# A change to a kernel

A Trainium2 kernel in raw Bass. Each change is traced through the code before it is run; then its result is given, and at the end why.

## The inputs

From the reference program:

~~~python
D_MODEL = 1024
BATCH = 1
SEQ = 256
DEPTH = 2
GRID_W = 64
CTX_LEN = 256
HEAD_DIM = 64
N_HEADS_TOTAL = D_MODEL // HEAD_DIM
A_HEADS = N_HEADS_TOTAL // 2
A_KV_HEADS = A_HEADS // 4
A_REP = A_HEADS // A_KV_HEADS
B_HEADS = N_HEADS_TOTAL // 4
C_HEADS = N_HEADS_TOTAL // 4
DIFF_DIM = HEAD_DIM // 2
WIN_H_MAX = 8
WIN_W = 16
Q_BLOCK = 128
FFN_DIM = ((8 * D_MODEL // 3 + 127) // 128) * 128
ROPE_THETA = 10000.0
EPS = 1e-6
IN_SIZES = (A_HEADS * HEAD_DIM, A_KV_HEADS * HEAD_DIM, A_KV_HEADS * HEAD_DIM,
            B_HEADS * HEAD_DIM, B_HEADS * HEAD_DIM, B_HEADS * HEAD_DIM,
            C_HEADS * HEAD_DIM, C_HEADS * HEAD_DIM, C_HEADS * HEAD_DIM)
IN_COLS = A_HEADS * HEAD_DIM + 2 * A_KV_HEADS * HEAD_DIM + 3 * B_HEADS * HEAD_DIM + 3 * C_HEADS * HEAD_DIM
N_META = 16
BLOCK = 128
N_PAD = BLOCK - N_META
FOX_HEADS = 8
FOX_HEAD_DIM = D_MODEL // 16
FOX_WIDTH = FOX_HEADS * FOX_HEAD_DIM
GLA_HEADS = 4
GLA_WIDTH = D_MODEL // 2
GLA_DK = GLA_DV // 2
def setup_inputs(seed=0):
    out = dict(first_inputs(seed))
    for name, value in second_inputs(seed + 1).items():
        if name != "x":
            out[name + "_2"] = value
    return out
def setup_inputs(seed=0):
    import zlib
    import numpy as np
    out = dict(_drawn_inputs(seed))
    spreads = {}
    factors = {'g_norm1': 8.0,
     'gq_a': 8.0,
     'gk_a': 8.0,
     'gq_b': 8.0,
     'gk_b': 8.0,
     'rpb_b': 8.0,
     'gq_c': 8.0,
     'gk_c': 8.0,
     'lambda_q1': 6.446,
     'lambda_k1': 5.477,
     'lambda_q2': 5.983,
     'lambda_k2': 3.208,
     'g_subln': 22.815,
     'g_norm2': 5.505,
     'conv_b': 5.971,
     'g_gla_out_2': 95.966,
     'g_post_ffn1_2': 24.032,
     'g_pre_ffn2_2': 22.549,
     'g_post_ffn2_2': 45.577,
     'w_alpha_up_2': 4.149,
     'b_alpha_2': 8.0,
     'b_f_2': 64.0,
     'g_pre_ffn1_2': 8.0,
     'g_pre_mix_2': 8.0,
     'g_post_mix_2': 26.657}
    for name, (base, spread) in spreads.items():
        noise = np.random.default_rng([zlib.crc32(name.encode()), seed]).standard_normal(out[name].shape)
        drawn = base * np.exp(spread * noise) if base else spread * noise
        out[name] = __import__('jax').numpy.asarray(drawn.astype(out[name].dtype))
    for name, factor in factors.items():
        out[name] = (out[name] * factor).astype(out[name].dtype)
    return out
~~~

## The kernel

This version passes the check below. Parts that the changes do not touch are left out, as marked.

~~~python
import math
from contextlib import ExitStack
import numpy as np
import concourse.bass as bass
from concourse import mybir
F32 = mybir.dt.float32
F32R = mybir.dt.float32r
I32 = mybir.dt.int32
ALU = mybir.AluOpType
ACT = mybir.ActivationFunctionType
AX = mybir.AxisListType
P = 128
# ... lines 13 to 15 left out
TX = 256
TC = 256
T1 = TX + TC
NMETA = 16
T2 = NMETA + TX
T2P = 384
EPS = 1e-6
NEG = -1e30
RING = 4
CH = KT * P
# ... lines 26 to 29 left out
DOWN_PARTS = (8, 8, 6)
# ... lines 31 to 38 left out
def vector_rows():
    at, n = {("c", 0): 0, ("c_ctx", 0): 8}, 16
# ... lines 41 to 66 left out
        self.name, self.source, self.n, self.tiles, self.n0, self.g0 = name, source, n, tiles, n0, g0
def plan():
# ... lines 69 to 83 left out
        if sum(n for _, _, n, _ in spec[:i]) % 2:
            spec.insert(i - 2, spec.pop(i + 2))
    stages, n0, g0 = {}, 0, 0
    for name, source, n, tiles in spec:
        stages[name] = Stage(name, source, n, tiles, n0, g0)
        n0 += n
        g0 += tiles
# ... lines 91 to 98 left out
class Unit:
    def __init__(self, rows, maps, nk, kts, qt, obank, ocol, sums, last):
        self.rows, self.maps, self.nk, self.kts = rows, maps, nk, kts
        self.qt, self.obank, self.ocol, self.sums, self.last = qt, obank, ocol, sums, last
        self.m0 = self.pairs = 0
def build_program(nc, io):
# ... lines 105 to 107 left out
    with ctx:
        top = [0]
        def sb(name, shape, dtype=F32, at=None):
            size = 4 * int(np.prod(shape[1:]))
            size = -(-size // 32) * 32
            if at is None:
                at = top[0]
                top[0] += size
            return nc.alloc_sbuf_tensor_at(name, [P] + list(shape[1:]), dtype, offset=base + at)
        slab_bytes = 212832
        slab = ctx.enter_context(nc.sbuf_tensor("slab", [P, slab_bytes // 4], F32))
        base = nc.sbuf_base - slab_bytes if nc.sbuf_base >= slab_bytes else 0
        xT = sb("xT", [P, KT, T1])
        hH = sb("hH", [P, KT, T1], F32R)
        hL = sb("hL", [P, KT, T1], F32R)
        raw = sb("raw", [P, RING, CH])
        wh = sb("wh", [P, RING, CH], F32R)
# ... lines 125 to 130 stand in the diff
        amod = sb("amod", [P, 2, KT, 2])
        qgain = sb("qgain", [P, 8])
        lam = sb("lam", [P, 8])
        silu32 = sb("silu32", [P, KT, 2])
        ada_sum = sb("ada_sum", [P, NADA, 2])
        nmax = sb("nmax", [P, 2])
# ... lines 137 to 139 left out
        arena = top[0]
        actH = sb("actH", [P, FT, T1], F32R)
        actL = sb("actL", [P, FT, T1], F32R)
        ffn_top = top[0]
        conv = sb("conv", [P, 2, 2, T1])
        act32 = sb("act32", [P, 2, T1])
        first_top = top[0]
        top[0] = arena
        nsq = sb("nsq", [P, KT, T1])
        nh32 = sb("nh32", [P, KT, T1])
        nrstd = sb("nrstd", [P, 2, T1])
        top[0] = arena
        rows_in = sb("rows_in", [P, n_rows // P, P])
        top[0] = arena
        qk = sb("qk", [P, 13, T1])
        ka_swap = sb("ka_swap", [P, T1])
        v_tok = sb("v_tok", [P, 4, 640])
        bias_b = sb("bias_b", [P, 2, 4, TX])
# ... lines 158 to 168 stand in the diff
        top[0] = ada_at
        ada_raw = sb("ada_raw", [P, ADA_RING, CH])
        ada_rows = sb("ada_rows", [P, 2, 4 * P])
        attn_top = max(attn_top, top[0])
        shared_top = max(first_top, attn_top)
        assert shared_top <= slab_bytes, shared_top
        top[0] = arena
# ... lines 176 to 181 left out
        keep = top[0]
# ... lines 183 to 185 left out
        norm2_top = top[0]
        top[0] = keep
# ... lines 188 to 193 left out
        mix_top = top[0]
        top[0] = arena
        sel8 = sb("sel8", [P, 8])
        causal = sb("causal", [P, P])
        cum8 = sb("cum8", [P, T2])
        wal = sb("wal", [P, 2, P])
        fox_lo = top[0]
        nsel8 = sb("nsel8", [P, 8, P])
        probs2 = sb("probs2", [P, 4, T2])
# ... lines 203 to 208 stand in the diff
        cb = sb("cb", [P, 2, T2])
        dec = sb("dec", [P, 2, 2, T2])
# ... lines 211 to 216 stand in the diff
        edge = sb("edge", [P, 4, 2, P])
        att = sb("att", [P, 2, 4, P])
        attx = sb("attx", [P, 2, 4, P])
        attx1 = sb("attx1", [P, 2, 2, P])
        assert top[0] <= fox_hi
        top[0] = mix_hi
        assert top[0] <= arena + 2 * 4 * FT * T2, (top[0], arena + 2 * 4 * FT * T2)
        top[0] = max(mix_top, norm2_top, shared_top)
        assert top[0] <= slab_bytes, top[0]
        ps = ctx.enter_context(nc.psum_tensor("ps", [P, 8, BANK], F32))
        def sem(name):
            return ctx.enter_context(nc.semaphore(name))
# ... lines 229 to 238 left out
        tables_loaded = sem("tables_loaded")
# ... lines 240 to 243 left out
        mix_tables = sem("mix_tables")
# ... lines 245 to 260 left out
        sub_root = sem("sub_root")
        x_tile = sem("x_tile")
        t_ready = sem("t_ready")
        hh_ready = sem("hh_ready")
        h_ready = sem("h_ready")
        x_ready = sem("x_ready")
# ... lines 267 to 272 stand in the diff
        roped = sem("roped")
        swap_ready = sem("swap_ready")
        bias_ready = sem("bias_ready")
        s_ready = sem("s_ready")
        max_ready = sem("max_ready")
        probs_ready = sem("probs_ready")
# ... lines 279 to 301 left out
        cum_ready = sem("cum_ready")
# ... lines 303 to 349 left out
        def segments(n):
            if n.T == T1:
                return ((0, TX, 0), (TX, TC, 1))
            return ((0, n.T, 0),)
        def first_units(l):
            units = []
            for qt in range(4 if l == 0 else 2):
                nk, k0 = (T1, 0) if qt < 2 else (TC, TX)
                for h in range(16):
                    maps = []
                    if h < 8:
                        g, p0 = h // 4, (h % 2) * 64
                        k = qk[p0:p0 + 64, 8, :] if g == h % 2 else ka_swap[p0:p0 + 64, :]
                        maps = [(qk[p0:p0 + 64, h // 2, qt * P:(qt + 1) * P], k[:, k0:k0 + nk], [])]
                        v0 = g * 64
                    elif h < 12:
                        hb = h - 8
                        p0 = (hb % 2) * 64
                        extra = [(ident[:], bias_b[:, qt, hb, :], 0, TX)] if qt < 2 else []
                        maps = [(qk[p0:p0 + 64, 4 + hb // 2, qt * P:(qt + 1) * P],
                                 qk[p0:p0 + 64, 9 + hb // 2, k0:k0 + nk], extra)]
                        v0 = P + hb * 64
                    else:
                        hc = h - 12
                        for m in range(2):
                            p0 = (hc % 2) * 64 + 32 * m
                            maps.append((qk[p0:p0 + 32, 6 + hc // 2, qt * P:(qt + 1) * P],
                                         qk[p0:p0 + 32, 11 + hc // 2, k0:k0 + nk], []))
                        v0 = 384 + hc * 64
                    kts = [(kt * P, P, v_tok[:, (k0 // P) + kt, v0:v0 + 64]) for kt in range(nk // P)]
                    sums = [h] if h < 12 else [12 + 2 * (h - 12), 13 + 2 * (h - 12)]
                    units.append(Unit(rows=P, maps=maps, nk=nk, kts=kts, qt=qt, obank=h // 8, ocol=(h % 8) * 64,
                                      sums=sums, last=h == 15))
            return units
        def fox_units():
            units = []
            for qt, (q0, m) in enumerate(FOX_TILES):
# ... lines 387 to 394 stand in the diff
                                      last=h == 7))
            return units
        class Attention:
            pass
        attentions, bases = {}, dict(units=0, maps=0, pairs=0, tiles=0, normed=0)
        for key in (("a", 0), ("a", 1), ("f", 0), ("f", 1)):
# ... lines 401 to 404 left out
            a.u0, a.m0, a.c0, a.t0, a.n0 = (bases[k] for k in ("units", "maps", "pairs", "tiles", "normed"))
# ... lines 406 to 412 left out
            tiles = 4 if (a.first and key[1] == 0) else 2 if a.first else 3
            a.tiles = tiles
# ... lines 415 to 417 left out
            bases["tiles"] += tiles
            bases["normed"] += tiles if a.first else 0
            a.probs, a.probsT, a.o_tok = (probs, probsT, o_tok) if a.first else (probs2, probsT2, o_tok2)
            a.ends = [i for i, u in enumerate(a.units) if u.last]
# ... lines 422 to 426 left out
        def head_tiles(l):
            tq = T1 if l == 0 else TX
            return ([(8, 1, 0, 0, T1), (9, 3, 0, None, T1), (10, 3, 0, None, T1), (11, 5, 1, 1, T1), (12, 5, 1, 1, T1)]
                    + [(t, 0, 0, 0, tq) for t in range(4)] + [(4, 2, 0, None, tq), (5, 2, 0, None, tq)]
                    + [(6, 4, 1, 1, tq), (7, 4, 1, 1, tq)])
        N_HEADT = 13
        ropes_before = [0]
        for t in head_tiles(0):
            ropes_before.append(ropes_before[-1] + (t[3] is not None))
        N_ROPE = ropes_before[-1]
# ... lines 437 to 450 left out
        for qt, e in enumerate(a.ends):
            first = a.ends[qt - 1] + FINAL2 + 2 if qt else 2
            for i in range(ADA_GROUPS // len(a.ends)):
                at = first + 3 * i
# ... lines 455 to 463 left out
        def _(sp):
# ... lines 465 to 472 left out
            for st in stages.values():
# ... lines 474 to 476 left out
                for s in steps(sp, st.n, 12 if down else RING, peel=st.name == "out0"):
                    slot = (st.n0 + s.k) % RING
                    sp.wait_ge(l_split, st.n0 + s.j + 1)
                    if down:
                        part = s.k % 3
                        size = DOWN_PARTS[part] * P
                        src = w[bass.ds(s.over(0, 3), 1), :, part * CH:part * CH + size].rearrange("o p c -> (o p) c")
                    else:
                        size = CH
                        src = w[bass.ds(s.j + first, 1)].rearrange("o p c -> (o p) c")
                    sp.dma_start(raw[:, slot, 0:size], src).then_inc(raw_loaded[slot], 16)
                    if st.name == "out0" and s.j == RING - 1:
                        sp.wait_ge(roped, N_ROPE)
                        sp.wait_ge(head_n, N_HEADT)
                        sp.wait_ge(head_ss, N_HEADT)
# ... lines 492 to 496 left out
        def _(pool):
            pool.dma_start(ident[:], io["ident"]).then_inc(tables_loaded, 16)
            pool.dma_start(xT[:, :, 0:TX], io["xT"].rearrange("(k p) t -> p k t", p=P)).then_inc(x_loaded, 16)
            pool.dma_start(xT[:, :, TX:T1], io["ctxT"].rearrange("(k p) t -> p k t", p=P)).then_inc(x_loaded, 16)
            for l in range(2):
                pool.wait_ge(h_ready, 8 * (2 * l + 1))
                pool.dma_start(rope[:], io["rope"]).then_inc(attn_tables, 16)
                pool.dma_start(blocks[:], io["blocks"]).then_inc(attn_tables, 16)
# ... lines 505 to 512 left out
            for l in range(2):
                pool.wait_ge(y_ready, y_tiles[f"down1_{l}"] + 8)
                for dst, name in ((sel8[0:8], "sel8"), (nsel8[0:8], "nsel8"), (causal[:], "causal"), (lmask[:], "lmask"),
                                  (wal[32:48], "wal%d" % l)):
                    src = io["w_alpha"][l].rearrange("r (t c) -> r t c", c=P) if name.startswith("wal") else io[name]
                    pool.dma_start(dst, src).then_inc(mix_tables, 16)
        @block.tensor
        def _(pe):
# ... lines 521 to 582 left out
            def norm(n):
                pe.wait_ge(sum_ready, n.idx + 1)
                pe.matmul(ps[:, 5, 0:n.T], ones[:], n.nrstd[:, 0, 0:n.T], start=True, stop=True).then_inc(ss_ready, 1)
            def attention(a):
# ... lines 587 to 632 left out
                for i in range(n + FINAL2 + 1):
                    if i < n:
                        scores(a.units[i])
                    if a is attentions["a", 0]:
# ... lines 637 to 654 left out
                    for qt, e in enumerate(a.ends):
# ... lines 656 to 659 left out
            pe.wait_ge(tables_loaded, 16)
            pe.wait_ge(consts_set, 1)
            for g in range(n_rows // P):
                last = pe.transpose(ps[:, g // 4, (g % 4) * P:(g % 4 + 1) * P], rows_in[:, g, :], ident[:])
            last.then_inc(cols_psum, 1)
            for l in range(2):
                pe.wait_ge(lam_prod, l + 1)
# ... lines 667 to 674 stand in the diff
                        g = 2 * s.i + par
# ... lines 676 to 681 stand in the diff
                feature_major(S[f"q{l}"], tq, n=n)
                feature_major(S[f"k{l}"], T1)
# ... lines 684 to 704 stand in the diff
                pe.wait_ge(swap_ready, l + 1)
                pe.wait_ge(bias_ready, l + 1)
                pe.wait_ge(qkv_ready, QKV1 * (l + 1))
                a = attentions["a", l]
                attention(a)
                pe.wait_ge(ol_ready, a.t0 + a.tiles)
                feature_major(S[f"out{l}"], tq)
                n = norms["n2", l]
                norm(n)
# ... lines 714 to 717 left out
            for l in range(2):
                def ffn(which):
                    n = norms[f"pre_ffn{which}", l]
                    norm(n)
                    up, dn = f"up{which}_{l}", f"down{which}_{l}"
# ... lines 723 to 725 left out
                    norm(norms[f"post_ffn{which}", l])
                ffn(1)
                n = norms["pre_mix", l]
                norm(n)
                for i, st in enumerate(mix_stages(l)):
                    if st.name[1] == "v":
                        token_major(st, [t0 for t0, _ in (FOX_TILES if st.name[0] == "f" else GLA_CHUNKS)])
                    else:
                        feature_major(st, T2, n=None if i else n)
                pe.wait_ge(mix_tables, 16 * 5 * (l + 1))
# ... lines 736 to 739 left out
                pe.wait_ge(cum_ready, l + 1)
# ... lines 741 to 743 left out
                pe.wait_ge(ol_ready, a.t0 + a.tiles)
                pe.wait_ge(oh_ready, a.t0 + a.tiles)
# ... lines 746 to 811 left out
        def _(act):
            links = [0]
            def link(ins):
                links[0] += 1
                ins.then_inc(act_chain, 1)
                act.wait_ge(act_chain, links[0])
            def split(st, s, ahead=AHEAD):
                base = st.n0 + ahead
# ... lines 820 to 822 left out
                act.wait_ge(raw_loaded[slot], s.over(base, RING) * 16 + 16)
                act.wait_ge(chunk_used, base + s.j + 1)
                act.activation(wh[:, slot, :], raw[:, slot, :], ACT.Copy).then_inc(h_split, 1)
            def wait_tile(st, s, last=None):
                act.wait_ge(chunk_used, RING + st.n0 + (s.j if last is None else last) + 1)
            def norm(n):
                T = n.T
                for k in range(KT):
                    if n.follows:
                        act.wait_ge(x_tile, 8 * (post_before[n.idx] - 1) + k + 1)
                    act.activation(n.nsq[:, k, 0:T], n.src[:, k, 0:T], ACT.Square, scale=D ** -0.5).then_inc(sq_ready, 1)
                act.activation(lam[:, 7:8], eps_col[:], ACT.Sqrt)
                act.wait_ge(ss_ready, n.idx + 1)
                act.activation(n.nrstd[:, 1, 0:T], ps[:, 5, 0:T], ACT.Sqrt, bias=eps_col[:]).then_inc(root_ready, 1)
                if n.kind == "post":
                    return
                base = 8 * split_before[n.idx]
                for k in range(KT):
                    act.wait_ge(t_ready, base + k + 1)
                    for t0, tn, c in segments(n):
                        shift = {}
                        if n.kind == "mod":
                            shift = dict(bias=mod[:, (24 if n.which else 0) + k, c:c + 1])
                        ins = act.activation(hH[:, k, t0:t0 + tn], n.nh32[:, k, t0:t0 + tn],
                                             ACT.Identity if shift else ACT.Copy, **shift)
                    ins.then_inc(hh_ready, 1)
            def sub_root_of(rows, done, n):
                act.wait_ge(sub_sum, done + 1)
                act.activation(osq[0:rows, 1, :], osq[0:rows, 0, :], ACT.Sqrt, bias=eps_col[0:rows],
                               scale=1.0 / n).then_inc(sub_root, 1)
            def attention(a):
                def exps(u):
                    for i in range(len(u.maps)):
# ... lines 856 to 860 left out
                        act.activation(a.probs[0:u.rows, m % 4, 0:u.nk], ps[0:u.rows, 4 + m % 2, 0:u.nk], ACT.Exp,
                                       bias=nmax[0:u.rows, m % 2:m % 2 + 1],
# ... lines 863 to 878 left out
                def round_out(qt):
                    rows = a.units[a.ends[qt]].rows
                    q0 = qt * P
# ... lines 882 to 930 left out
            for l in range(2):
                act.wait_ge(lam_sum, l + 1)
                act.activation(lam[:, 2:4], ps[:, 6, 0:2], ACT.Exp).then_inc(lam_exp, 1)
# ... lines 934 to 937 left out
                norm(norms["n1", l])
                tq = T1 if l == 0 else TX
# ... lines 940 to 943 left out
                def raw_tiles(st, first, T):
                    for s in steps(act, st.n, RING):
# ... lines 946 to 948 left out
                        act.activation(qk[:, bass.ds(s.j + first, 1), 0:T].rearrange("p a t -> p (a t)"),
                                       ps[:, bank, 0:T], ACT.Copy).then_inc(bank_free[bank], 1)
                raw_tiles(S[f"q{l}"], 0, tq)
                raw_tiles(S[f"k{l}"], 8, T1)
# ... lines 953 to 955 left out
                tiles = head_tiles(l)
                for i in range(len(tiles) + 1):
                    if i < len(tiles):
                        g = N_HEADT * l + i
                        if i >= 2:
                            act.wait_ge(head_ss, g - 1)
                        t, T = tiles[i][0], tiles[i][4]
                        if i == 0:
# ... lines 964 to 975 stand in the diff
                        act.activation(ka_swap[64:128, :], qk[0:64, 8, :], ACT.Copy).then_inc(swap_ready, 1)
                attention(attentions["a", l])
                for s in steps(act, 8, RING):
                    split(S[f"out{l}"], s)
                act.wait_ge(x_ready, 8 * (2 * l + 1))
                norm(norms["n2", l])
# ... lines 982 to 988 left out
                for s in steps(act, st.n, RING, peel=1):
# ... lines 990 to 993 left out
                    if part == 0 and not (isinstance(pair, int) and pair < 2):
                        act.wait_ge(act32_ready, p0 + pair - 1)
                    tap, b = row["conv_w", l] + 44 + FT * part, row["conv_b", l] + FT * part
                    act.activation(conv[:, r, part, 0:tq], ps[:, bank, 0:tq], ACT.Identity,
                                   bias=cols[:, bass.ds(pair + b, 1)],
                                   scale=cols[:, bass.ds(pair + tap, 1)]).then_inc(conv_mid, 1)
                    if part == 1:
                        if not (isinstance(pair, int) and pair == 0):
# ... lines 1002 to 1008 left out
            act.activation(y2[:, :, NMETA:T2], xT[:, :, 0:TX], ACT.Copy).then_inc(stream_moved, 1)
# ... lines 1010 to 1013 left out
            for l in range(2):
# ... lines 1015 to 1035 left out
                def to_sbuf(st, dst, T, func=ACT.Copy):
                    for s in steps(act, st.n, RING):
# ... lines 1038 to 1040 left out
                        act.activation(dst(s), ps[:, bank, 0:T], func).then_inc(bank_free[bank], 1)
                def one(buf, first=0):
                    return lambda s: buf[:, bass.ds(s.j + first, 1), :].rearrange("p a t -> p (a t)")
                for st in mix_stages(l):
# ... lines 1045 to 1047 left out
                    elif kind == "qk":
                        for j in range(st.n):
# ... lines 1050 to 1053 left out
                            act.activation(qk2[:, j, :], ps[:, bank, 0:T2], ACT.Copy,
                                           scale=0.125 if j < 4 or 8 <= j < 10 else 1.0).then_inc(bank_free[bank], 1)
# ... lines 1056 to 1064 left out
                act.wait_ge(mix_tables, 16 * 5 * (l + 1))
# ... lines 1066 to 1076 left out
                act.activation(z2[:, 1], z2[:, 2], ACT.Ln, bias=1.0).then_inc(z_ln, 1)
                attention(attentions["f", l])
                for lev in range(-1, GLA_LEVELS):
                    act.wait_ge(dec_in, 8 * l + lev + 2)
                    if lev == -1:
                        act.activation(edge[:, 0, :, 0:NMETA], edge[:, 0, :, 0:NMETA], ACT.Exp)
                        act.activation(edge[:, 1:4], edge[:, 1:4], ACT.Exp)
                        act.activation(dec[:, 1, :, 0:P], dec[:, 1, :, 0:P], ACT.Exp).then_inc(dec_ready, 1)
                        continue
                    c0 = 0 if lev < 4 else NMETA
                    act.activation(dec[:, 0, :, c0:T2], dec[:, 0, :, c0:T2], ACT.Exp).then_inc(dec_ready, 1)
# ... lines 1088 to 1124 left out
        def _(dve):
            links = [0]
            def link(ins):
                links[0] += 1
                ins.then_inc(dve_chain, 1)
                dve.wait_ge(dve_chain, links[0])
            def split(st, s, ahead=AHEAD):
                base = st.n0 + ahead
# ... lines 1133 to 1135 left out
                dve.wait_ge(h_split, base + s.j + 1)
                dve.tensor_tensor(wl[:, slot, :], raw[:, slot, :], wh[:, slot, :].bitcast(F32),
                                  ALU.subtract).then_inc(l_split, 1)
# ... lines 1139 to 1144 left out
            def add_square(n):
                k = summed.get(n.idx, 0) + 1
                summed[n.idx] = k
                T = n.T
                dve.wait_ge(sq_ready, 8 * n.idx + k + 1)
                ins = dve.tensor_tensor(n.nrstd[:, 0, 0:T], n.nsq[:, 0, 0:T] if k == 1 else n.nrstd[:, 0, 0:T],
# ... lines 1151 to 1155 left out
            def norm(n, follower=None, before_scale=None):
                T = n.T
                while summed.get(n.idx, 0) < KT - 1:
                    add_square(n)
                dve.wait_ge(root_ready, n.idx + 1)
                link(dve.reciprocal(n.nrstd[:, 1, 0:T], n.nrstd[:, 1, 0:T]))
                if before_scale:
                    before_scale()
                if n.kind == "post":
                    g0 = 8 * post_before[n.idx]
                    for k in range(KT + 2):
                        if k < KT:
                            dve.scalar_tensor_tensor(n.nh32[:, k, 0:T], n.src[:, k, 0:T], gains2[:, n.layer, n.which, k:k + 1],
                                                     n.nrstd[:, 1, 0:T], ALU.mult, ALU.mult).then_inc(post_t, 1)
                        if k >= 2:
                            dve.wait_ge(post_t, g0 + k - 1)
                            dve.tensor_tensor(xT[:, k - 2, 0:T], n.nh32[:, k - 2, 0:T], xT[:, k - 2, 0:T],
                                              ALU.add).then_inc(x_tile, 1)
                        if follower and k >= 5:
                            add_square(follower)
                    dve.wait_ge(x_tile, g0 + KT)
                    dve.sem_inc(x_ready, 1)
                    return
                base = 8 * split_before[n.idx]
                for k in range(KT + 2):
                    if k < KT:
                        for t0, tn, c in segments(n):
                            gain = amod[:, n.which, k, c:c + 1] if n.kind == "mod" else col(n.which, n.layer, k)
                            ins = dve.scalar_tensor_tensor(n.nh32[:, k, t0:t0 + tn], n.src[:, k, t0:t0 + tn], gain,
                                                           n.nrstd[:, 1, t0:t0 + tn], ALU.mult, ALU.mult)
                        ins.then_inc(t_ready, 1)
                    if k >= 2:
                        j = k - 2
                        dve.wait_ge(t_ready, base + j + 1)
                        dve.wait_ge(hh_ready, base + j + 1)
                        for t0, tn, c in segments(n):
                            out, a32 = hL[:, j, t0:t0 + tn], n.nh32[:, j, t0:t0 + tn]
                            rounded = hH[:, j, t0:t0 + tn].bitcast(F32)
                            if n.kind == "mod":
                                shift = mod[:, (24 if n.which else 0) + j, c:c + 1]
                                ins = dve.scalar_tensor_tensor(out, a32, shift, rounded, ALU.add, ALU.subtract)
                            else:
                                ins = dve.tensor_tensor(out, a32, rounded, ALU.subtract)
                        ins.then_inc(h_ready, 1)
# ... lines 1200 to 1221 left out
            def attention(a):
# ... lines 1223 to 1230 left out
                def combine(u):
# ... lines 1232 to 1237 left out
                    dve.scalar_tensor_tensor(p0, p0, rinv[:, b, s0:s0 + 1], p1, ALU.mult, ALU.add).then_inc(w_ready, 1)
                def normalise(qt):
# ... lines 1240 to 1252 left out
                    if a.first:
# ... lines 1254 to 1257 left out
                        link(dve.tensor_tensor(sq, o[:, 12:16], o[:, 12:16], ALU.mult))
                        dve.tensor_reduce(osq[:, 0, :], sq, AX.X, ALU.add).then_inc(sub_sum, 1)
                        dve.wait_ge(sub_root, sub_before[a.first, a.layer] + qt + 1)
                        link(dve.reciprocal(osq[:, 2, :], osq[:, 1, :]))
                        last = dve.tensor_tensor(o[:, 12:16], o[:, 12:16],
                                                 osq[:, 2, :].unsqueeze(2).to_broadcast([P, 4, 64]), ALU.mult)
                    last.then_inc(o_normed, 1)
                def rest_out(qt):
                    rows = a.units[a.ends[qt]].rows
                    q0 = qt * P
# ... lines 1268 to 1270 left out
                    last = dve.tensor_tensor(hL[:, 0:4, q0:q0 + rows], v, hH[:, 0:4, q0:q0 + rows].bitcast(F32), ALU.subtract)
                    if a.first:
                        v = ps[:, banks[1], :].rearrange("p (t c) -> p t c", c=P)
                        dve.tensor_tensor(hL[:, 4:6, q0:q0 + P], v[:, 0:2], hH[:, 4:6, q0:q0 + P].bitcast(F32), ALU.subtract)
                        last = dve.scalar_tensor_tensor(hL[:, 6:8, q0:q0 + P], v[:, 2:4], qgain[:, 6:7],
                                                        hH[:, 6:8, q0:q0 + P].bitcast(F32), ALU.mult, ALU.subtract)
                    last.then_inc(ol_ready, 1)
                n = len(a.units)
                for i in range(n + FINAL2 + 1):
                    if i < n:
                        maxima(a.units[i])
                    if a is attentions["a", 0] and i in ada_copy:
# ... lines 1283 to 1285 left out
                    for qt, e in enumerate(a.ends):
                        if a is attentions["a", 0] and i == e + 1:
                            dve.wait_ge(ada_turned, ADA_GROUPS + ada_done[qt])
                            g0, g1 = ada_done[qt - 1] if qt else 0, ada_done[qt]
                            dve.tensor_copy(ada_sum[:, 4 * g0:4 * g1, :].rearrange("p t c -> p (t c)"),
                                            ps[:, ada_bank(g0) + 1, 8 * g0:8 * g1]).then_inc(ada_copied, 1)
                        if i == e + FINAL1:
# ... lines 1293 to 1298 stand in the diff
            dve.sem_inc(consts_set, 1)
            dve.sem_inc(l_split, RING)
            for b in range(4):
                dve.sem_inc(bank_free[b], 1)
            dve.wait_ge(cols_psum, 1)
            done = 0
# ... lines 1305 to 1308 left out
            link(last)
            dve.sem_inc(cols_ready, 1)
            for l in range(2):
                lam_init = 0.8 - 0.6 * math.exp(-0.3 * l)
                dve.tensor_tensor(lam[:, 0:1], col("lambda_q1", l), col("lambda_k1", l), ALU.mult)
                dve.tensor_tensor(lam[:, 1:2], col("lambda_q2", l), col("lambda_k2", l), ALU.mult).then_inc(lam_prod, 1)
                dve.wait_ge(lam_exp, l + 1)
                link(dve.tensor_tensor(lam[:, 4:5], lam[:, 3:4], lam[:, 2:3], ALU.subtract))
                dve.tensor_scalar(lam[:, 6:7], lam[:, 4:5], -lam_init, None, ALU.add)
                for i, (name, f) in enumerate((("gq_a", 0.125), ("gk_a", 1.0), ("gq_b", 0.125), ("gk_b", 1.0),
                                               ("gq_c", 32 ** -0.5), ("gk_c", 1.0), ("g_subln", 1.0 - lam_init))):
                    dve.tensor_scalar(qgain[:, i:i + 1], col(name, l), f, None, ALU.mult)
                def modulation():
# ... lines 1322 to 1327 left out
                    link(dve.tensor_tensor(mod[:], products, cols[:, r:r + NADA].unsqueeze(2).to_broadcast([P, NADA, 2]),
                                           ALU.add))
                    for w, name in ((0, "g_norm1"), (1, "g_norm2")):
                        r = row[name, l]
                        last = dve.scalar_tensor_tensor(amod[:, w], mod[:, 24 * w + 8:24 * w + 16, :], 1.0,
                                                        cols[:, r:r + KT].unsqueeze(2).to_broadcast([P, KT, 2]), ALU.add,
                                                        ALU.mult)
                    link(last)
                    dve.sem_inc(mod_ready, 1)
                norm(norms["n1", l], before_scale=modulation)
# ... lines 1338 to 1343 left out
                for qt in range(2):
                    v = bias_b[:, qt]
                    last = dve.tensor_tensor(v, v, band[:].unsqueeze(1).to_broadcast([P, 4, TX]), ALU.min)
                last.then_inc(bias_ready, 1)
                tiles = head_tiles(l)
                for i in range(len(tiles) + 1):
# ... lines 1350 to 1356 stand in the diff
                        t, which = tiles[i - 1][0], tiles[i - 1][3]
                        r = N_ROPE * l + ropes_before[i - 1]
                        b = r % 2
                        dve.wait_ge(rot_ready, r + 1)
                        dve.wait_ge(head_n, N_HEADT * l + i)
                        dve.tensor_tensor(rtmp[:, b, 0], qk[:, t, 0:TX], rope[:, 2 * which], ALU.mult)
                        link(dve.tensor_tensor(rtmp[:, b, 1], ps[:, 6 + r % 2, 0:TX], rope[:, 2 * which + 1], ALU.mult))
                        dve.tensor_tensor(qk[:, t, 0:TX], rtmp[:, b, 0], rtmp[:, b, 1], ALU.add).then_inc(roped, 1)
                attention(attentions["a", l])
                tq = T1 if l == 0 else TX
                add_gated(S[f"out{l}"], l, 16, tq, RING)
                norm(norms["n2", l])
                st = S[f"up{l}"]
                p0 = pair0[f"up{l}"]
                segs = tq // TX
                def rest_act(back, j):
                    dve.wait_ge(actH_ready, p0 + j + 1)
                    one = (slice(None), bass.ds(j, 1), slice(0, tq))
                    dve.tensor_tensor(actL[one].rearrange("p a t -> p (a t)"), act32[:, back % 2, 0:tq],
                                      actH[one].rearrange("p a t -> p (a t)").bitcast(F32), ALU.subtract).then_inc(actL_ready, 1)
                for s in steps(dve, st.n, RING, peel=1):
# ... lines 1378 to 1385 left out
                    dve.scalar_tensor_tensor(y[:, :, 1:TX], v[:, :, 0:TX - 1], cols[:, bass.ds(pair + w0, 1)],
                                             y[:, :, 1:TX], ALU.mult, ALU.add).then_inc(conv_tap, 1)
                    dve.wait_ge(conv_tap, g + 1)
                    ins = dve.scalar_tensor_tensor(y[:, :, 0:TX - 1], v[:, :, 1:TX], cols[:, bass.ds(pair + w0 + 88, 1)],
                                                   y[:, :, 0:TX - 1], ALU.mult, ALU.add)
                    ins.then_inc(bank_free[bank], 1)
                    if part == 1:
# ... lines 1393 to 1397 left out
                        dve.tensor_tensor(act32[:, r, 0:tq], conv[:, r, 0, 0:tq], conv[:, r, 1, 0:tq],
                                          ALU.mult).then_inc(act32_ready, 1)
# ... lines 1400 to 1409 left out
            for l in range(2):
                def ffn(which):
# ... lines 1412 to 1414 left out
                    def rest_act(back, j):
                        dve.wait_ge(actH_ready, p0 + j + 1)
                        one = (slice(None), bass.ds(j, 1), slice(0, T2))
                        dve.tensor_tensor(actL2[one].rearrange("p a t -> p (a t)"), act32b[:, back % 2, :],
                                          actH2[one].rearrange("p a t -> p (a t)").bitcast(F32),
                                          ALU.subtract).then_inc(actL_ready, 1)
                    for s in steps(dve, st.n, RING, peel=1):
                        split(st, s)
                        pair = s.over(0, 2)
                        if s.k % 2 == 1:
# ... lines 1425 to 1429 left out
                            if not (isinstance(pair, int) and pair < 2):
                                dve.wait_ge(actL_ready, p0 + pair - 1)
                            dve.tensor_tensor(act32b[:, r, :], silu2[:, r, :], ps[:, bank, 0:T2],
                                              ALU.mult).then_inc(act32_ready, 1)
                            dve.wait_ge(act32_ready, p0 + pair + 1)
                            dve.sem_inc(bank_free[bank], 1)
                            if not (isinstance(pair, int) and pair == 0):
                                rest_act(s.k // 2 + 1, pair - 1)
                    rest_act(FT - 1, FT - 1)
                    splits(S[f"down{which}_{l}"], 24, 12)
                    after = ("pre_mix", l) if which == 1 else ("pre_ffn1", l + 1)
                    norm(norms[f"post_ffn{which}", l], norms.get(after))
                ffn(1)
                norm(norms["pre_mix", l])
                for st in mix_stages(l):
                    splits(st, st.n)
                dve.wait_ge(z_in, l + 1)
                dve.tensor_scalar(z5[0:8, 3, :], z5[0:8, 0, :], 0.0, None, ALU.min)
                link(dve.tensor_scalar(z2[:, 0], z2[:, 0], 0.0, None, ALU.min))
                dve.wait_ge(z_ln, l + 1)
                dve.tensor_tensor(z5[0:8, 3, :], z5[0:8, 3, :], z5[0:8, 1, :], ALU.subtract)
                link(dve.tensor_tensor(z2[:, 0], z2[:, 0], z2[:, 1], ALU.subtract))
# ... lines 1452 to 1459 stand in the diff
                                                      ALU.mult, ALU.add)
                link(last)
                attention(attentions["f", l])
                ends = [cb[:, :, c0 + n - 1:c0 + n] for c0, n in GLA_CHUNKS]
                dve.tensor_tensor(edge[:, 0, :, 0:NMETA], ends[0].to_broadcast([P, 2, NMETA]), cb[:, :, 0:NMETA], ALU.subtract)
                dve.tensor_tensor(edge[:, 1], ends[1].to_broadcast([P, 2, P]), cb[:, :, 16:144], ALU.subtract)
                dve.tensor_copy(edge[:, 2], cb[:, :, 16:144])
                dve.tensor_copy(edge[:, 3], cb[:, :, 144:272])
                dve.tensor_tensor(dec[:, 1, :, 0:P], ends[1].to_broadcast([P, 2, P]), cb[:, :, 144:272],
                                  ALU.add).then_inc(dec_in, 1)
                q, k = qk2[:, 8:10, :], qk2[:, 10:12, :]
                dve.wait_ge(dec_ready, 8 * l + 1)
                dve.tensor_tensor(edge[:, 0, :, 0:NMETA], edge[:, 0, :, 0:NMETA], k[:, :, 0:NMETA], ALU.mult)
                dve.tensor_tensor(edge[:, 1], edge[:, 1], k[:, :, 16:144], ALU.mult)
                dve.tensor_tensor(edge[:, 2], edge[:, 2], q[:, :, 16:144], ALU.mult)
                dve.tensor_tensor(edge[:, 3], edge[:, 3], q[:, :, 144:272], ALU.mult)
                dve.tensor_tensor(dec[:, 1, :, 0:P], dec[:, 1, :, 0:P], q[:, :, 144:272], ALU.mult).then_inc(xlev_ready, 1)
                dve.memset(att[:], 0.0)
                link(dve.memset(att0[0:NMETA], 0.0))
# ... lines 1479 to 1481 left out
                def read_level(lev):
                    par = lev % 2
                    dve.wait_ge(lev_psum, 8 * l + lev + 1)
                    for half in range(2):
                        dve.copy_predicated(att[:, half], lmask[:, lev, :].unsqueeze(1).to_broadcast([P, 4, P]),
                                            ps[:, 4 + 2 * par + half, :].rearrange("p (j c) -> p j c", c=P))
                        if lev < 4 or lev == GLA_LEVELS:
                            dve.copy_predicated(att0[0:NMETA, half],
                                                lmask[0:NMETA, lev, 0:NMETA].unsqueeze(1).to_broadcast([NMETA, 2, NMETA]),
# ... lines 1491 to 1493 left out
                for lev in range(GLA_LEVELS):
# ... lines 1495 to 1508 left out
                    for c0, n in parts:
                        for t in range(2):
                            dlo, dup = halves(dec[:, 0, t, :], c0, n, b)
                            xlo, xup = halves(xlev[:, lev % 2, t, :], c0, n, b)
                            klo, _ = halves(k[:, t, :], c0, n, b)
                            _, qup = halves(q[:, t, :], c0, n, b)
# ... lines 1515 to 1519 left out
                for c in range(3):
# ... lines 1521 to 1524 left out
                    dve.tensor_reduce(osq[0:rows, 0, :], v, AX.X, ALU.add).then_inc(sub_sum, 1)
                    dve.wait_ge(sub_root, sub_before[False, l] + c + 1)
                    link(dve.reciprocal(osq[0:rows, 2, :], osq[0:rows, 1, :]))
                    dve.tensor_tensor(v, ps[0:rows, c, :].rearrange("p (h c) -> p h c", c=P),
                                      osq[0:rows, 2, :].unsqueeze(2).to_broadcast([rows, 4, P]), ALU.mult).then_inc(gla_n, 1)
                dve.wait_ge(gla_tp, 3 * (l + 1))
                for h in range(4):
                    dve.scalar_tensor_tensor(z2[:, h // 2, h % 2, :], ps[:, 4 + h, 0:T2], col("g_gla_out_2", l, h),
                                             gr[:, h, :], ALU.mult, ALU.mult).then_inc(gla_m, 1)
                for h in range(4):
                    dve.wait_ge(gla_h, 4 * l + h + 1)
                    dve.tensor_tensor(hL[:, 4 + h, 0:T2], z2[:, h // 2, h % 2, :], hH[:, 4 + h, 0:T2].bitcast(F32),
                                      ALU.subtract).then_inc(gla_l, 1)
                for st, half in ((S[f"foxo_{l}"], 0), (S[f"glao_{l}"], 1)):
                    for s in steps(dve, 4, RING):
                        split(st, s)
                        wait_tile(st, s)
                        for o in range(2):
                            t = 2 * s.k + o
                            bank = (st.g0 + t) % 4
                            if half == 0:
                                dve.tensor_tensor(y2[:, t, :], ps[:, bank, 0:T2], gates[:, t, :],
                                                  ALU.mult).then_inc(bank_free[bank], 1)
                            else:
                                ins = dve.tensor_tensor(gates[:, 8 + t, :], ps[:, bank, 0:T2], gates[:, 8 + t, :], ALU.mult)
                                ins.then_inc(bank_free[bank], 1)
                                dve.drain()
                                dve.tensor_tensor(y2[:, t, :], y2[:, t, :], gates[:, 8 + t, :],
                                                  ALU.add).then_inc(merge_y, 1)
                for t in range(8):
                    dve.wait_ge(merge_h, 8 * l + t + 1)
                    dve.tensor_tensor(actL2[:, t, :], y2[:, t, :], actH2[:, t, :].bitcast(F32),
                                      ALU.subtract).then_inc(merge_l, 1)
# ... lines 1558 to 1560 left out
def constant_tables():
# ... lines 1562 to 1572 left out
    blocks = np.zeros((P, 3, P), f)
# ... lines 1574 to 1584 left out
    causal = np.where(i[None] <= i[:, None], f(0), f(NEG)).astype(f)
# ... lines 1586 to 1596 left out
def laid_out(a):
# ... lines 1598 to 1621 left out
    qk = np.concatenate([w[:, :, 0:512], w[:, :, 768:1024], w[:, :, 1536:1792], w[:, :, 512:640], w[:, :, 1024:1280],
# ... lines 1623 to 1657 left out
~~~

## The check

Each version is built for the chip and then run in the instruction-level simulator with its race detector on. The run must end, and the outputs must be finite and agree with the reference within bounds. A version can fail by a data race, a semaphore race, a deadlock, NaN or inf, wrong values, a read of memory that it has not written, or a refusal by the build. The simulator fills memory that was never written with NaN and refuses most reads of bytes that still belong to an earlier tile.

## Change 1, to the kernel above

~~~diff
--- before.py
+++ after.py
@@ -125,6 +125,8 @@
         wl = sb("wl", [P, RING, CH], F32R)
         ident = sb("ident", [P, P])
         ones = sb("ones", [P, P])
+        same_place = {}
+        same_place["ident"] = nc.alloc_sbuf_tensor_at("ident_r", [P, P], F32R, offset=base + top[0] - 8 * P)
         cols = sb("cols", [P, n_rows])
         eps_col = sb("eps_col", [P, 1])
         mod = sb("mod", [P, NADA, 2])
@@ -158,11 +160,14 @@
         band = sb("band", [P, TX])
         rope = sb("rope", [P, 4, TX])
         blocks = sb("blocks", [P, 3, P])
+        rtmp = sb("rtmp", [P, 2, 2, TX])
+        probs_at = top[0]
         probs = sb("probs", [P, 4, T1])
         probsT = sb("probsT", [P, 2, 4 * P])
         o_tok = sb("o_tok", [P, 2, D])
-        rtmp = sb("rtmp", [P, 2, 2, TX])
         ada_at = top[0]
+        top[0] = probs_at
+        hln = sb("hln", [P, 13, T1])
         hsq = sb("hsq", [P, 2, T1])
         hrs = sb("hrs", [P, 2, T1])
         attn_top = top[0]
@@ -203,6 +208,8 @@
         probsT2 = sb("probsT2", [P, 2, 3 * P])
         o_tok2 = sb("o_tok2", [P, 2, 512])
         fox_hi = top[0]
+        for t, shape, at in (("sel8", [P, 8], arena), ("causal", [P, P], arena + 32), ("nsel8", [P, 8, P], fox_lo)):
+            same_place[t] = nc.alloc_sbuf_tensor_at(t + "_r", shape, F32R, offset=base + at)
         z5_at = top[0]
         z5 = sb("z5", [P, 4, T2])
         z2 = sb("z2", [P, 3, 2, T2])
@@ -211,6 +218,8 @@
         xlev = sb("xlev", [P, 2, 2, T2])
         att0 = sb("att0", [P, 2, 2, NMETA])
         lmask = sb("lmask", [P, GLA_LEVELS + 1, P], I32)
+        cum_h = nc.alloc_sbuf_tensor_at("cum_h", [P, T2], F32R, offset=base + z5_at)
+        cum_l = nc.alloc_sbuf_tensor_at("cum_l", [P, T2], F32R, offset=base + z5_at + 4 * T2)
         og = nc.alloc_sbuf_tensor_at("og", [P, 2, 512], F32, offset=base + z5_at)
         mix_hi = top[0]
         top[0] = fox_lo
@@ -267,6 +276,7 @@
         qkv_ready = sem("qkv_ready")
         head_sq = sem("head_sq")
         head_ss = sem("head_ss")
+        head_ln = sem("head_ln")
         head_rs = sem("head_rs")
         head_n = sem("head_n")
         rot_ready = sem("rot_ready")
@@ -387,8 +397,10 @@
                 nk = q0 + m
                 for h in range(8):
                     p0, t = (h % 2) * 64, h // 2
-                    extra = [(nsel8[0:8, h, 0:m], cum8[0:8, 0:nk], 0, nk), (cum8[0:8, q0:q0 + m], sel8[0:8, h:h + 1].to_broadcast([8, nk]), 0, nk),
-                             (ident[0:m, 0:m], causal[0:m, 0:m], q0, m)]
+                    pick = same_place["sel8"][0:8, h:h + 1].to_broadcast([8, nk])
+                    extra = [(same_place["nsel8"][0:8, h, 0:m], c[0:8, 0:nk], 0, nk) for c in (cum_h, cum_l)]
+                    extra += [(c[0:8, q0:q0 + m], pick, 0, nk) for c in (cum_h, cum_l)]
+                    extra += [(same_place["ident"][0:m, 0:m], same_place["causal"][0:m, 0:m], q0, m)]
                     maps = [(qk2[p0:p0 + 64, t, q0:q0 + m], qk2[p0:p0 + 64, 4 + t, 0:nk], extra)]
                     kts = [(k0, kn, fv[0:kn, kt, h * 64:h * 64 + 64]) for kt, (k0, kn) in enumerate(FOX_TILES[:qt + 1])]
                     units.append(Unit(rows=m, maps=maps, nk=nk, kts=kts, qt=qt, obank=0, ocol=h * 64, sums=[h],
@@ -667,8 +679,9 @@
                 pe.matmul(ps[:, 6, 0:2], ones[:], lam[:, 0:2], start=True, stop=True).then_inc(lam_sum, 1)
                 tq = T1 if l == 0 else TX
                 n = norms["n1", l]
-                norm(n)
-                if l == 0:
+                if l == 1:
+                    norm(n)
+                else:
                     pe.wait_ge(silu_c_ready, 1)
                     for s in steps(pe, NADA, 8, peel=1):
                         par = s.k // 4
@@ -676,6 +689,8 @@
                         if s.k % 4 == 0 and not (isinstance(g, int) and g < 2):
                             pe.wait_ge(ada_row_ready, g - 1)
                         ada_chunk(ps[0:2, par, s.k % 4 * P:(s.k % 4 + 1) * P], 0, g, s.k % 4)
+                        if isinstance(s.j, int) and s.j == 6:
+                            norm(n)
                         if s.k % 4 == 3 and not (isinstance(g, int) and g == 0):
                             turn_rows(4, 0, g - 1, 1 - par)
                     turn_rows(4, 0, ADA_GROUPS - 1, (ADA_GROUPS - 1) % 2)
@@ -684,21 +699,20 @@
                 token_major(S[f"v{l}"], [t * P for t in range(4)])
                 pe.wait_ge(attn_tables, 16 * 7 * (l + 1))
                 tiles = head_tiles(l)
-                for i in range(len(tiles) + 1):
-                    if i < len(tiles):
-                        g = N_HEADT * l + i
-                        pe.wait_ge(head_sq, g + 1)
-                        if i >= 2:
-                            pe.wait_ge(head_rs, g - 1)
-                        T = tiles[i][4]
-                        pe.matmul(ps[:, 4 + i % 2, 0:T], blocks[:, tiles[i][2], :], hsq[:, i % 2, 0:T], start=True,
-                                  stop=True).then_inc(head_ss, 1)
-                    if i >= 1 and tiles[i - 1][3] is not None:
-                        r = N_ROPE * l + ropes_before[i - 1]
-                        pe.wait_ge(head_n, N_HEADT * l + i)
+                for i, (_, _, size, _, T) in enumerate(tiles):
+                    g = N_HEADT * l + i
+                    pe.wait_ge(head_sq, g + 1)
+                    if i >= 2:
+                        pe.wait_ge(head_ln, g - 1)
+                    pe.matmul(ps[:, 4 + i % 2, 0:T], blocks[:, size, :], hsq[:, i % 2, 0:T], start=True,
+                              stop=True).then_inc(head_ss, 1)
+                for i, (t, _, _, turned, _) in enumerate(tiles):
+                    if turned is not None:
+                        r = N_ROPE * l + ropes_before[i]
+                        pe.wait_ge(head_n, N_HEADT * l + i + 1)
                         if r >= 2:
                             pe.wait_ge(roped, r - 1)
-                        pe.matmul(ps[:, 6 + r % 2, 0:TX], blocks[:, 2, :], qk[:, tiles[i - 1][0], 0:TX], start=True,
+                        pe.matmul(ps[:, 6 + r % 2, 0:TX], blocks[:, 2, :], qk[:, t, 0:TX], start=True,
                                   stop=True).then_inc(rot_ready, 1)
                 pe.wait_ge(roped, N_ROPE * (l + 1))
                 pe.wait_ge(head_n, N_HEADT * (l + 1))
@@ -964,12 +978,16 @@
                             act.wait_ge(qkv_ready, QKV1 * (l + 1))
                         act.activation(hsq[:, i % 2, 0:T], qk[:, t, 0:T], ACT.Square).then_inc(head_sq, 1)
                     if i >= 1:
-                        g = N_HEADT * l + i - 1
                         b, T = (i - 1) % 2, tiles[i - 1][4]
-                        act.wait_ge(head_ss, g + 1)
-                        if i - 1 >= 2:
-                            act.wait_ge(head_n, g - 1)
-                        act.activation(hrs[:, b, 0:T], ps[:, 4 + b, 0:T], ACT.Sqrt, bias=eps_col[:]).then_inc(head_rs, 1)
+                        act.wait_ge(head_ss, N_HEADT * l + i)
+                        act.activation(hln[:, i - 1, 0:T], ps[:, 4 + b, 0:T], ACT.Ln, bias=eps_col[:]).then_inc(head_ln, 1)
+                act.wait_ge(head_ln, N_HEADT * (l + 1))
+                for i in range(len(tiles)):
+                    g = N_HEADT * l + i
+                    if i >= 2:
+                        act.wait_ge(head_n, g - 1)
+                    T = tiles[i][4]
+                    act.activation(hrs[:, i % 2, 0:T], hln[:, i, 0:T], ACT.Exp, scale=-0.5).then_inc(head_rs, 1)
                     if i == 3:
                         act.wait_ge(roped, N_ROPE * l + 1)
                         act.activation(ka_swap[0:64, :], qk[64:128, 8, :], ACT.Copy)
@@ -1293,6 +1311,8 @@
                             normalise(qt)
                         if i == e + FINAL2:
                             rest_out(qt)
+            dve.wait_ge(tables_loaded, 16)
+            dve.tensor_copy(same_place["ident"][:], ident[:])
             dve.memset(ones[:], 1.0)
             dve.memset(eps_col[:], EPS)
             dve.drain()
@@ -1350,7 +1370,6 @@
                     if i < len(tiles):
                         t, gcol, _, _, T = tiles[i]
                         dve.wait_ge(head_rs, N_HEADT * l + i + 1)
-                        link(dve.reciprocal(hrs[:, i % 2, 0:T], hrs[:, i % 2, 0:T]))
                         dve.scalar_tensor_tensor(qk[:, t, 0:T], qk[:, t, 0:T], qgain[:, gcol:gcol + 1], hrs[:, i % 2, 0:T],
                                                  ALU.mult, ALU.mult).then_inc(head_n, 1)
                     if i >= 1 and tiles[i - 1][3] is not None:
@@ -1452,8 +1471,13 @@
                 link(dve.tensor_scalar(z2[:, 0], z2[:, 0], 1.0 / 16.0, None, ALU.mult))
                 dve.memset(xlev[:, 1], 1.0)
                 link(dve.memset(xlev[:, 0], 1.0))
-                dve.tensor_tensor_scan(cum8[0:8, :], xlev[0:8, 0, 0, :], z5[0:8, 3, :], 0.0, ALU.mult,
-                                       ALU.add).then_inc(cum_ready, 1)
+                link(dve.tensor_tensor_scan(cum8[0:8, :], xlev[0:8, 0, 0, :], z5[0:8, 3, :], 0.0, ALU.mult, ALU.add))
+                dve.wait_ge(mix_tables, 16 * 5 * (l + 1))
+                dve.tensor_copy(same_place["sel8"][0:8], sel8[0:8])
+                dve.tensor_copy(same_place["nsel8"][0:8], nsel8[0:8])
+                dve.tensor_copy(same_place["causal"][:], causal[:])
+                link(dve.tensor_copy(cum_h[0:8, :], cum8[0:8, :]))
+                dve.tensor_tensor(cum_l[0:8, :], cum8[0:8, :], cum_h[0:8, :].bitcast(F32), ALU.subtract).then_inc(cum_ready, 1)
                 for c0, n in GLA_CHUNKS:
                     for t in range(2):
                         last = dve.tensor_tensor_scan(cb[:, t, c0:c0 + n], xlev[:, 0, 0, 0:n], z2[:, 0, t, c0:c0 + n], 0.0,
~~~

### Trace

1. Hunks in order.
- `same_place["ident"]`: F32R name at `top[0] - 8 * P`, just after `ident` and `ones`.
- Attention arena: `rtmp` moves before `probs`; `hln` [P,13,512] starts at `probs_at`; `hsq`/`hrs` follow `hln`.
- F32R names for `sel8`, `causal`, `nsel8`; `cum_h`/`cum_l` at `z5_at` and `z5_at + 4 * T2`.
- New semaphore `head_ln`.
- `fox_units`: extras become five F32R pairs.
- PE: `norm(n)` of layer 0 moves into the ada loop at `s.j == 6`; head loop splits in two.
- ACT: Sqrt becomes Ln into `hln`, then a second loop of Exp into `hrs`.
- DVE: in-place `ident` copy; reciprocal of `hrs` removed; rounding copies and `cum_h`/`cum_l` before `cum_ready`.

2. Does `ident_r` lie on `ident`? `ident` and `ones` take 128·4 = 512 bytes each, so `top[0] - 1024` is the start of `ident`. `dve.wait_ge(tables_loaded, 16)` precedes the copy, and the drain and `consts_set` follow it. PE waits `consts_set` before its first transpose. The copy changes no value, as `ident` is zeros and ones, and the pool's load needs nothing from DVE.

3. Arena bytes from `arena`: qk 26624, ka_swap to 28672, v_tok to 38912, bias_b to 47104, band to 48128, rope to 52224, blocks to 53760, rtmp to 57856. probs 8192, probsT 4096, o_tok 8192 end at 78336 = `ada_at`, the same place as before. `hln` takes 26624, to 84480, so its tail covers 6144 bytes of `ada_raw`. `hsq`, `hrs` end at 92672. `first_top` is 2·45056 + 8192 + 4096 = 102400 (FT = 22 from DOWN_PARTS), so these buffers do not raise the maximum.

4. Can the ada DMA overwrite `hln` or the moved `hsq`/`hrs`? Before the second-layer ada loads, at `out0` with `s.j == RING - 1`, SP waits `roped`, `head_n` and `head_ss` at full count. `head_n` = 13 means that DVE passed `head_rs` 13, hence all Exp reads of `hln` completed and all `hrs` reads are done. `head_ss` = 13 frees `hsq`. The source of the first-layer ada chunks is left out; their PE reads precede q0, and the first `hsq` write waits `qkv_ready`, so they are earlier either way.

5. Can `probs`, `probsT` or `o_tok` be written over live `hln`? PE enters attention after `wait_ge(head_n, N_HEADT * (l + 1))`, which again follows every Exp. The probabilities need the scores, and the other two buffers follow the probabilities. For layer 1, `hln` is written after `head_ss` of that layer, which PE issues after attention 0, out0 and down0. That also covers the actL bytes beneath.

6. Head ring, ACT against PE. ACT i=0: Square 0. i=1: Square 1, wait `head_ss` 1, Ln 0, `head_ln` 1. i=2: wait `head_ss` 1, Square 2, wait `head_ss` 2, Ln 1. PE tile 2: `head_sq` 3, `head_ln` g-1 = 1, so bank 4 has been read. Middle, i=7: PE waits `head_ln` 6, which covers tile 5, the last user of bank 5. Last, i=13: ACT waits `head_ss` 13 and writes `hln[12]`. Layer 1 adds 13 to both sides. The Ln loop needs nothing from DVE, so PE ends its first loop.

7. Exp loop. `act.wait_ge(head_ln, N_HEADT * (l + 1))` closes the same-engine read after write. i=0 and 1 write both `hrs` slots; i=2 waits `head_n` 1, tile 0 scaled; i=12 waits 11, tile 10 scaled. For i=3, `roped` 1 is needed: DVE at its i=1 has `head_rs` 2, scales tile 1, and waits `rot_ready` 1; PE's second loop supplied that after `head_n` 1. No cycle forms, and tile 8 is fully scaled and turned before the `ka_swap` copies.

8. Removed waits: PE's `head_rs` wait guarded banks 4/5 and is replaced by `head_ln`. The removed DVE link served only the reciprocal. In the rotation loop, tile i waits `head_n` 13l+i+1, and bank 6 + r%2 waits `roped` r-1. DVE's rope reads that bank after `rot_ready` r+1. The arithmetic is exp(-0.5·ln(ss+eps)), the same reciprocal root, finite since eps is positive; the Trainium skill gives exp a 400 ULP generation budget, small for this use.

9. Moved norm. Does PE reach `s.j == 6` as an int? `peel=1` with group 8 makes i=0 concrete, as `isinstance(g, int) and g < 2` presumes. For j=0..6, g is 0 or 1, so no `ada_row_ready` wait and no `turn_rows` occurs before it. At j=7 `turn_rows` for g=0 comes, after the norm matmul has been issued. DVE reaches `modulation` after `root_ready`, which the norm supplies. The norm writes bank 5; the chunks use banks 0 and 1. `silu_c_ready` now comes before the norm: its producer is left out, but ACT's `norm` waits `t_ready`, which needs modulation, so an ACT producer must already stand before that norm. The printed lines show no cycle.

10. Fox operands. `sel8` is 32 bytes, so `causal` at `arena + 32` is right; `nsel8` is at `fox_lo`. DVE waits `mix_tables` 80(l+1), then rounds exactly the rows PE reads: [0:8], [0:8] and all of `causal`. Reloading for layer 1 follows `y_ready` of down1_1, past the layer-0 reads.

11. `cum_h`/`cum_l` overwrite z5 rows 0 and 1. Row 0 was read by the min and by ACT before `z_ln`; row 1 by the subtract before the scan. The scan reads row 3 and is linked. `cum_h` is linked before the subtract, and `cum_ready` hangs on the subtract, last in DVE's FIFO, so all earlier copies are complete. PE waits `cum_ready`. `og` spans 4096 bytes here, but its visible use is after DVE's attention, when PE has finished the scores.

12. Is the F32R form legal and accurate? Each extra pairs F32R with F32R; every row is written under an F32R name by an engine. Sizes m = 128, 128, 16 and nk = 128, 256, 272 are even. High plus low parts restore nearly full precision; selectors are small constants and -1e30 only masks. `pick` has step 0 as the moving operand; the Trainium skill does not say that float32r forbids it, so a small risk stays. The score-issuing lines are left out.

13. Weighing: no printed access is unordered and no wait cycle appears. The riskiest new access is `hln` over `ada_raw` and `probs`, closed by `sp.wait_ge(head_n, N_HEADT)` and PE's matching wait before attention. The zero-step F32R operand is the remaining doubt. The forecast is a pass.

Verdict before the run: it passes the check (chance of passing: 77 in 100).

### Result

The version read memory that it had not written, or went out of bounds.

~~~text
RuntimeError: Attempt to read data for sbuf tensor ident_55 (id: 13) accessed memory that's potentially conflicting with
  - ident_r_57 (line 129, 
~~~

## Trying a fix

The printed part of the message, cut after `line 129`, refuses a read of `ident_55`, because `ident_r_57`, allocated at line 129 of the changed file, holds those bytes. The pool DMA fills `ident`; DVE then runs `dve.tensor_copy(same_place["ident"][:], ident[:])`, whose write gives all 128·4 = 512 bytes per partition to `ident_r`. Only then does `consts_set` let PE transpose `rows_in` with `ident[:]`. That added copy set the fault off; equal values do not help. Every later reader needs the last-written tensor, viewed as F32 where needed. One view at the declaration covers left-out readers too and needs no extra space. The `sel8`, `nsel8` and `causal` copies have no printed reader under their old names afterwards, and layer 1 reloads them before copying.

~~~diff
--- before.py
+++ after.py
@@ -124,8 +124,9 @@
         wh = sb("wh", [P, RING, CH], F32R)
         wl = sb("wl", [P, RING, CH], F32R)
-        ident = sb("ident", [P, P])
+        ident_in = sb("ident", [P, P])
         ones = sb("ones", [P, P])
         same_place = {}
         same_place["ident"] = nc.alloc_sbuf_tensor_at("ident_r", [P, P], F32R, offset=base + top[0] - 8 * P)
+        ident = same_place["ident"][:].bitcast(F32)
         cols = sb("cols", [P, n_rows])
         eps_col = sb("eps_col", [P, 1])
@@ -508,5 +509,5 @@
         @block.gpsimd
         def _(pool):
-            pool.dma_start(ident[:], io["ident"]).then_inc(tables_loaded, 16)
+            pool.dma_start(ident_in[:], io["ident"]).then_inc(tables_loaded, 16)
             pool.dma_start(xT[:, :, 0:TX], io["xT"].rearrange("(k p) t -> p k t", p=P)).then_inc(x_loaded, 16)
             pool.dma_start(xT[:, :, TX:T1], io["ctxT"].rearrange("(k p) t -> p k t", p=P)).then_inc(x_loaded, 16)
@@ -1313,5 +1314,5 @@
                             rest_out(qt)
             dve.wait_ge(tables_loaded, 16)
-            dve.tensor_copy(same_place["ident"][:], ident[:])
+            dve.tensor_copy(same_place["ident"][:], ident_in[:])
             dve.memset(ones[:], 1.0)
             dve.memset(eps_col[:], EPS)
~~~

The DMA and the copy's source keep the old F32 name; every read through `ident` now addresses `ident_r`, the last writer, as `hH` is already read through `bitcast(F32)`. PE still waits `consts_set`, and no byte or semaphore count changes. The new risk is small: left-out lines must accept a sliced view in place of a tensor. Faults hidden until now, such as the zero-step F32R operand or the norm moved within the ada loop, weigh more. A pass is likelier than not. Chance of passing: 77 in 100.

The patched version passed the check.

The run confirms the one-name cure, and with it the guess that left-out readers accept a view. It was not run on a chip. The patch only quiets the check: the same DMA, copy and reads touch the same 512 bytes per partition in the same order with the same values. It gives up no overlap and no part of the change. The zero-step F32R operand and the moved norm were not tested alone.

## Why change 1 failed

The deciding rule comes from the check's text and the message: most reads under a name whose bytes were last written under another name are refused, whatever the values. Before the change no printed line wrote the bytes of `ident` under a second name (`slab` covers them but is not written in the printed lines), so they stayed with `ident` from the DMA on.

On a chip only the checker should object (not run): the copy leaves zeros and ones, and `dve.drain()`, `consts_set` and PE's wait order it before PE's reads.

The trace in hindsight. Step 2 went wrong. It showed that `ident_r` lies exactly on `ident`, then closed on ordering and on "The copy changes no value". It assumed that equal bytes make the two names interchangeable, without asking under which name each later read goes.

Besides the transpose, the printed `extra = [(ident[:], bias_b[:, qt, hb, :], 0, TX)]` reads the old name after the copy.

Step 10 did the same kind of check for `sel8`, `nsel8` and `causal` by place and order, without the names of later reads; there the conclusion holds, because the printed fox extras read only the new names. Step 13 named `hln` and the zero-step F32R operand as the main risks; both remain in the patched version, which passed. Its forecast of a pass fell with step 2. The byte sums of step 3 and the head-ring counts of steps 6 and 7 recount correctly.

To carry over. When a change writes a buffer's bytes through a second tensor name, list every later read of those bytes and the name it uses. Under this checker most reads of them by the old name are refused until they are written again under that name, even if the values are identical.
